# A change to a kernel

A Trainium2 kernel in Tile. Each change is traced through the code before it is run; then its result is given, and at the end why.

## The inputs

From the reference program:

~~~python
D_MODEL = 2048
BATCH = 1
SEQ = 256
DEPTH = 1
HEAD_DIM = 128
N_ATT_HEADS = D_MODEL // (2 * HEAD_DIM)
N_RET_HEADS = D_MODEL // (2 * HEAD_DIM)
D_ATT = N_ATT_HEADS * HEAD_DIM
D_RET = N_RET_HEADS * HEAD_DIM
D_MIX = D_ATT + D_RET
D_IN_PROJ = 3 * D_ATT + 4 * D_RET
DILATED_PATTERNS = ((128, 1), (512, 4), (2048, 16))
RET_CHUNK = 128
D_FF = -(-(8 * D_MODEL) // (3 * 256)) * 256
EPS = 1e-6
kernel_name = 'hybrid_dilated_attn_retention_block'
_drawn_inputs = setup_inputs
def setup_inputs(seed: int = 0) -> dict:
    key = jax.random.key(seed)
    ks = jax.random.split(key, 16)
    f32 = jnp.float32
    nrm = lambda k, shape, scale: jax.random.normal(k, shape, f32) * scale
    gain = lambda k, shape: 1.0 + 0.01 * jax.random.normal(k, shape, f32)
    base = np.log(-np.log(1.0 - 2.0 ** (-5.0 - np.arange(N_RET_HEADS)))).astype(np.float32)
    base = jnp.asarray(base)[None, :]
    return {
        'x': jax.random.normal(ks[0], (BATCH, SEQ, D_MODEL), f32),
        'norm_mix_w': gain(ks[1], (DEPTH, D_MODEL)),
        'w_in': nrm(ks[2], (DEPTH, D_MODEL, D_IN_PROJ), D_MODEL ** -0.5),
        'ret_decay_fwd': base + 0.05 * jax.random.normal(ks[3], (DEPTH, N_RET_HEADS), f32),
        'ret_decay_bwd': base + 0.05 * jax.random.normal(ks[4], (DEPTH, N_RET_HEADS), f32),
        'ret_norm_w': gain(ks[5], (DEPTH, D_RET)),
        'w_out': nrm(ks[6], (DEPTH, D_MIX, D_MODEL), D_MIX ** -0.5),
        'norm_ffn_w': gain(ks[7], (DEPTH, D_MODEL)),
        'w_gate': nrm(ks[8], (DEPTH, D_MODEL, D_FF), D_MODEL ** -0.5),
        'w_up': nrm(ks[9], (DEPTH, D_MODEL, D_FF), D_MODEL ** -0.5),
        'w_down': nrm(ks[10], (DEPTH, D_FF, D_MODEL), D_FF ** -0.5),
        'norm_final_w': gain(ks[11], (D_MODEL,)),
    }
def setup_inputs(seed=0):
    import zlib
    import numpy as np
    out = dict(_drawn_inputs(seed))
    spreads = {}
    factors = {'norm_mix_w': 5.845, 'ret_norm_w': 8.0, 'norm_ffn_w': 8.0, 'norm_final_w': 5.812}
    for name, (base, spread) in spreads.items():
        noise = np.random.default_rng([zlib.crc32(name.encode()), seed]).standard_normal(out[name].shape)
        drawn = base * np.exp(spread * noise) if base else spread * noise
        out[name] = __import__('jax').numpy.asarray(drawn.astype(out[name].dtype))
    for name, factor in factors.items():
        out[name] = (out[name] * factor).astype(out[name].dtype)
    return out
~~~

## The kernel

This version passes the check below.

~~~python
import math
from contextlib import ExitStack
import concourse.bass as bass
import concourse.tile as tile
from concourse import mybir
from concourse._compat import with_exitstack
from concourse.masks import make_identity
F32 = mybir.dt.float32
F32R = mybir.dt.float32r
AF = mybir.ActivationFunctionType
ALU = mybir.AluOpType
AX = mybir.AxisListType
P = 128
D = 2048
S = 256
DH = 128
NH = 8
FF = 5632
EPS = 1e-6
KT = D // P
CB = 256
PK = 8
SCALE = DH ** -0.5
NEG = -1e30
FH = FF // 2
KH = FH // P
def pieces_of(n_k):
    return [(k, min(PK, n_k - k)) for k in range(0, n_k, PK)]
@with_exitstack
def encoder_layer(ctx: ExitStack, tc: tile.TileContext, xT, wm, wf, wl, wr, dec_f, dec_b, tab, w_in, w_out, w_gu, w_dn, yT):
    nc = tc.nc
    const = ctx.enter_context(tc.tile_pool(name="const", bufs=1))
    rawp = ctx.enter_context(tc.tile_pool(name="rawp", bufs=3))
    wsp = ctx.enter_context(tc.tile_pool(name="wsp", bufs=5))
    actp = ctx.enter_context(tc.tile_pool(name="actp", bufs=22))
    resp = ctx.enter_context(tc.tile_pool(name="resp", bufs=8))
    tmp = ctx.enter_context(tc.tile_pool(name="tmp", bufs=10))
    acc = ctx.enter_context(tc.tile_pool(name="acc", bufs=3, space=bass.MemoryType.PSUM))
    psm = ctx.enter_context(tc.tile_pool(name="psm", bufs=2, space=bass.MemoryType.PSUM))
    def atile(name):
        return actp.tile([P, 2, 2, S], F32R, tag="act", name=name)
    def ttile(name):
        return tmp.tile([P, 2, S], F32, tag="tmp", name=name)
    def ps2(name):
        return acc.tile([P, 2, 2 * S], F32, tag="acc", name=name)
    def ps1(name):
        return psm.tile([P, 2 * S], F32, tag="psm", name=name)
    def split(dst, src, eng=None):
        nc.scalar.activation(dst[:, :, 0, :], src, AF.Copy)
        (eng or nc.vector).tensor_tensor(dst[:, :, 1, :], src, dst[:, :, 0, :].bitcast(F32), op=ALU.subtract)
    def bc(r):
        return r.unsqueeze(1).to_broadcast([P, 2, S])
    def load_piece(src, n, name):
        raw = rawp.tile([P, PK, CB], F32, tag="raw", name=f"raw_{name}")
        nc.sync.dma_start(raw[:, :n, :], src)
        out = []
        for k0 in range(0, n, 4):
            m = min(4, n - k0)
            ws = wsp.tile([P, 4, 2, CB], F32R, tag="ws", name=f"ws_{name}_{k0}")
            nc.scalar.activation(ws[:, :m, 0, :], raw[:, k0:k0 + m, :], AF.Copy)
            nc.vector.tensor_tensor(
                ws[:, :m, 1, :], raw[:, k0:k0 + m, :], ws[:, :m, 0, :].bitcast(F32), op=ALU.subtract
            )
            out += [(ws, j) for j in range(m)]
        return out
    def mm_feature(ps, ws, a, first, last):
        t, j = ws
        for f in range(2):
            nc.tensor.matmul(ps[:, f, :], t[:, j, 0, f * P:(f + 1) * P], a, start=first, stop=False)
            nc.tensor.matmul(ps[:, f, S:], t[:, j, 1, f * P:(f + 1) * P], a[:, 0, :], start=False, stop=last)
    def mm_token(ps, ws, a, first, last):
        t, j = ws
        for f in range(2):
            nc.tensor.matmul(ps[:, f, :], a[:, 0, f * P:(f + 1) * P], t[:, j, :, :], start=first, stop=False)
            nc.tensor.matmul(ps[:, f, CB:], a[:, 1, f * P:(f + 1) * P], t[:, j, 0, :], start=False, stop=last)
    def project(dram, a_tiles, name, by=mm_feature, ps=None, k=0, mid=None):
        ps = ps2(f"ps_{name}") if ps is None else ps
        for i, (src, n) in enumerate(dram):
            for ws in load_piece(src, n, f"{name}_{k}"):
                by(ps, ws, a_tiles[k], k == 0, k == len(a_tiles) - 1)
                k += 1
            if mid and i == 0:
                mid()
        return ps
    def add_parts(out, ps, name, scale=None):
        c = ttile(f"c_{name}")
        nc.scalar.activation(c, ps[:, :, S:], AF.Copy)
        nc.vector.tensor_tensor(out, ps[:, :, :S], c, op=ALU.add)
    nw = const.tile([P, 3 * KT + NH], F32, name="nw")
    nc.scalar.dma_start(nw[:, :KT], wm)
    ident = const.tile([P, P], F32, name="ident")
    make_identity(nc, ident)
    mean_d = const.tile([P, 1], F32, name="mean_d")
    nc.gpsimd.memset(mean_d, 1.0 / D)
    mean_h = const.tile([P, 1], F32, name="mean_h")
    nc.gpsimd.memset(mean_h, 1.0 / DH)
    mhalf = const.tile([P, 4], F32, name="mhalf")
    nc.gpsimd.memset(mhalf, -0.5)
    def rsqrt_rows(sq, mean, n, name):
        pm = ps1(f"pm_{name}")
        for i in range(n):
            nc.tensor.matmul(pm[:, i:i + 1], sq[:, i * P:(i + 1) * P], mean, start=True, stop=True)
        ms = tmp.tile([P, 4], F32, tag="ms", name=f"ms_{name}", bufs=2)
        nc.vector.tensor_scalar(ms[:, :n], pm[:, :n], EPS, None, op0=ALU.add)
        col = tmp.tile([P, 4], F32, tag="col", name=f"col_{name}", bufs=2)
        nc.gpsimd.tensor_tensor(col[:, :n], ms[:, :n], mhalf[:, :n], op=ALU.pow)
        pr = ps1(f"pr_{name}")
        for i in range(n):
            nc.tensor.transpose(pr[:, i * P:(i + 1) * P], col[:, i:i + 1].to_broadcast([P, P]), ident)
        return col, pr
    def norm_rows(sq2, name):
        sq = tmp.tile([P, S], F32, tag="sq1", name=f"sq1_{name}", bufs=1)
        nc.vector.tensor_tensor(sq, sq2[:, 0, :], sq2[:, 1, :], op=ALU.add)
        col, pr = rsqrt_rows(sq, mean_d, 2, name)
        cc = const.tile([P, 2], F32, name=f"rc_{name}")
        nc.vector.tensor_copy(cc, col[:, :2])
        rr = const.tile([P, S], F32, name=f"rr_{name}")
        nc.vector.tensor_copy(rr, pr[:, :S])
        return cc, rr
    def weigh_split(dst, src, w):
        for f in range(2):
            nc.scalar.activation(dst[:, f, 0, :], src[:, f, :], AF.Copy, scale=w[:, f:f + 1])
            nc.vector.scalar_tensor_tensor(
                dst[:, f, 1, :], src[:, f, :], w[:, f:f + 1], dst[:, f, 0, :].bitcast(F32),
                op0=ALU.mult, op1=ALU.subtract,
            )
    def sum_squares(accum, src, first, name):
        if first:
            nc.gpsimd.tensor_tensor(accum, src, src, op=ALU.mult)
        else:
            q = ttile(f"sq_{name}")
            nc.gpsimd.tensor_tensor(q, src, src, op=ALU.mult)
            nc.gpsimd.tensor_tensor(accum, accum, q, op=ALU.add)
    def block(w, b, n_k, cuts=None):
        out, k = [], 0
        for n in cuts or [n for _, n in pieces_of(n_k)]:
            out.append((w[b][:, k * CB:(k + n) * CB].rearrange("p (k c) -> p k c", c=CB), n))
            k += n
        return out
    xt, n1 = [], []
    sq_x = const.tile([P, 2, S], F32, name="sq_x")
    firsts = [(block(w_in, sec * 4, KT, [2] * (KT // 2)), ps2(f"ps_first{sec}")) for sec in range(2)]
    for c in range(KT // 2):
        t = resp.tile([P, 2, S], F32, tag="res", name=f"x_{c}")
        nc.sync.dma_start(t, xT[c])
        xt.append(t)
        a = atile(f"n1_{c}")
        weigh_split(a, t, nw[:, 2 * c:2 * c + 2])
        n1 += [a[:, f] for f in range(2)]
        for sec, (pcs, ps) in enumerate(firsts):
            (src, n), = pcs[c:c + 1]
            for f, ws in enumerate(load_piece(src, n, f"first{sec}_{c}")):
                mm_feature(ps, ws, n1[2 * c + f], c + f == 0, 2 * c + f == KT - 1)
        sum_squares(sq_x, t, c == 0, f"x{c}")
    nc.scalar.dma_start(nw[:, KT:2 * KT], wf)
    nc.scalar.dma_start(nw[:, 2 * KT:3 * KT], wl)
    nc.scalar.dma_start(nw[:, 3 * KT:], wr)
    tabs = const.tile([P, 4, 2, S], F32, name="tabs")
    nc.scalar.dma_start(tabs, tab)
    dist, lnc, ahead, behind = (tabs[:, i] for i in range(4))
    dec = const.tile([P, 2 * NH], F32, name="dec")
    nc.scalar.dma_start(dec[:, :NH], dec_f.partition_broadcast(P))
    nc.scalar.dma_start(dec[:, NH:], dec_b.partition_broadcast(P))
    rates = const.tile([P, 2 * NH], F32, name="rates")
    nc.scalar.activation(rates, dec, AF.Exp)
    r1 = norm_rows(sq_x, "x")
    def in_block(sec, j, name, by=mm_feature, mid=None):
        if j == 0 and sec < 2:
            return firsts[sec][1]
        return project(block(w_in, sec * 4 + j, KT), n1, name, by, mid=mid)
    def feature_parts(sec, j, name, mid=None):
        ps = in_block(sec, j, name, mid=mid)
        t = ttile(f"t_{name}")
        add_parts(t, ps, name)
        nc.gpsimd.tensor_tensor(t, t, bc(r1[1]), op=ALU.mult)
        a = atile(name)
        split(a, t)
        return a
    def token_parts(sec, j, name, mid=None):
        ps = in_block(sec, j, name, mm_token, mid=mid)
        t = ttile(f"t_{name}")
        c = ttile(f"c_{name}")
        for i in range(2):
            nc.scalar.activation(c[:, i, :], ps[:, i, CB:], AF.Copy, scale=r1[0][:, i:i + 1])
            nc.vector.scalar_tensor_tensor(
                t[:, i, :], ps[:, i, :CB], r1[0][:, i:i + 1], c[:, i, :], op0=ALU.mult, op1=ALU.add
            )
        a = atile(name)
        split(a, t)
        return a
    def halves(ps):
        return ps.rearrange("p (i t) -> p i t", i=2)
    def scores(q, k, f, name):
        ps = halves(ps1(f"ps_{name}"))
        for i in range(2):
            qh, ql = (q[:, f, u, i * P:(i + 1) * P] for u in range(2))
            nc.tensor.matmul(ps[:, i, :], qh, k[:, f, 0, :], start=True, stop=False)
            nc.tensor.matmul(ps[:, i, :], qh, k[:, f, 1, :], start=False, stop=False)
            nc.tensor.matmul(ps[:, i, :], ql, k[:, f, 0, :], start=False, stop=True)
        return ps
    def mix_values(v, pp, name):
        ps = halves(ps1(f"ps_{name}"))
        for f, p in enumerate(pp):
            for i in range(2):
                vh, vl = (v[:, i, u, f * P:(f + 1) * P] for u in range(2))
                nc.tensor.matmul(ps[:, f, :], vh, p[:, i, 0, :], start=i == 0, stop=False)
                nc.tensor.matmul(ps[:, f, :], vh, p[:, i, 1, :], start=False, stop=False)
                nc.tensor.matmul(ps[:, f, :], vl, p[:, i, 0, :], start=False, stop=i == 1)
        return ps
    mixed = [None] * KT
    todo = []
    def next_step():
        if todo:
            todo.pop(0)()
    def attention(j):
        q = feature_parts(0, j, f"qa{j}", next_step)
        next_step()
        k = feature_parts(1, j, f"ka{j}", next_step)
        next_step()
        ss = []
        def score():
            for f in range(2):
                h = 2 * j + f
                bias = ttile(f"ab{h}")
                nc.gpsimd.tensor_scalar(bias, dist, -(2.0 ** -(h + 1)), 0.0, op0=ALU.mult, op1=ALU.add)
                nc.gpsimd.tensor_tensor(bias, bias, lnc, op=ALU.add)
                ps = scores(q, k, f, f"sa{h}")
                s = ttile(f"s{h}")
                nc.vector.scalar_tensor_tensor(s, ps, SCALE, bias, op0=ALU.mult, op1=ALU.add)
                st = tmp.tile([P, 6], F32, tag="st", name=f"st{h}", bufs=4)
                nc.vector.tensor_reduce(st[:, 0:2], s, axis=AX.X, op=ALU.max, negate=True)
                for i in range(2):
                    nc.scalar.activation(
                        s[:, i, :], s[:, i, :], AF.Exp, bias=st[:, i:i + 1], accum_out=st[:, 2 + i:3 + i]
                    )
                nc.vector.reciprocal(st[:, 4:6], st[:, 2:4])
                for i in range(2):
                    nc.vector.tensor_scalar(s[:, i, :], s[:, i, :], st[:, 4 + i:5 + i], None, op0=ALU.mult)
                ss.append(s)
        v = token_parts(2, j, f"va{j}", score)
        pp = []
        def turn():
            for f in range(2):
                pt = halves(ps1(f"pt{2 * j + f}"))
                for i in range(2):
                    for u in range(2):
                        nc.tensor.transpose(
                            pt[:, i, u * P:(u + 1) * P], ss[f][:, u, i * P:(i + 1) * P], ident
                        )
                a = atile(f"p{2 * j + f}")
                split(a, pt)
                pp.append(a)
        def mix():
            ps = mix_values(v, pp, f"oa{j}")
            a = atile(f"ma{j}")
            split(a, ps)
            for f in range(2):
                mixed[2 * j + f] = a[:, f]
        todo.extend([turn, mix])
    def retention(j):
        q = feature_parts(3, j, f"qr{j}", next_step)
        next_step()
        k = feature_parts(4, j, f"kr{j}", next_step)
        next_step()
        pp = []
        def score():
            for f in range(2):
                h = 2 * j + f
                d = ttile(f"d{h}")
                nc.gpsimd.tensor_scalar(d, ahead, rates[:, h:h + 1], 0.0, op0=ALU.mult, op1=ALU.add)
                nc.vector.scalar_tensor_tensor(
                    d, behind, rates[:, NH + h:NH + h + 1], d, op0=ALU.mult, op1=ALU.add
                )
                nc.scalar.activation(d, d, AF.Exp)
                ps = scores(k, q, f, f"sr{h}")
                nc.vector.scalar_tensor_tensor(d, ps, SCALE, d, op0=ALU.mult, op1=ALU.mult)
                a = atile(f"r{h}")
                split(a, d)
                pp.append(a)
        v = token_parts(5, j, f"vr{j}", score)
        o = ttile(f"ort{j}")
        sq = ttile(f"orq{j}")
        def mix():
            ps = mix_values(v, pp, f"or{j}")
            nc.scalar.activation(o, ps, AF.Copy)
            nc.gpsimd.tensor_tensor(sq, o, o, op=ALU.mult)
        ps = in_block(6, j, f"gr{j}", mid=mix)
        g = ttile(f"g{j}")
        add_parts(g, ps, f"gr{j}")
        nc.gpsimd.tensor_tensor(g, g, bc(r1[1]), op=ALU.mult)
        nc.scalar.activation(g, g, AF.Silu)
        def close():
            _, pr = rsqrt_rows(sq.rearrange("p f t -> p (f t)"), mean_h, 4, f"r{j}")
            nc.vector.tensor_tensor(o, o, halves(pr), op=ALU.mult)
            for f in range(2):
                w = nw[:, 3 * KT + 2 * j + f:3 * KT + 2 * j + f + 1]
                nc.vector.scalar_tensor_tensor(o[:, f], o[:, f], w, g[:, f], op0=ALU.mult, op1=ALU.mult)
            a = atile(f"mr{j}")
            split(a, o)
            for f in range(2):
                mixed[NH + 2 * j + f] = a[:, f]
        todo.append(close)
    for j in range(NH // 2):
        attention(j)
    for j in range(NH // 2):
        retention(j)
    n2 = []
    sq_h = const.tile([P, 2, S], F32, name="sq_h")
    def close_out(ps, c):
        t = ttile(f"ho{c}")
        nc.scalar.activation(t, ps[:, :, S:], AF.Copy)
        nc.gpsimd.tensor_tensor(xt[c], xt[c], t, op=ALU.add)
        nc.vector.tensor_tensor(xt[c], ps[:, :, :S], xt[c], op=ALU.add)
        a = atile(f"n2_{c}")
        weigh_split(a, xt[c], nw[:, KT + 2 * c:KT + 2 * c + 2])
        n2.extend(a[:, f] for f in range(2))
        sum_squares(sq_h, xt[c], c == 0, f"h{c}")
    pcs = [block(w_out, c, KT) for c in range(KT // 2)]
    pss = [project(pcs[c][:1], mixed, f"o{c}", mid=next_step) for c in range(2)]
    for c in range(KT // 2):
        close_out(project(pcs[c][1:] if c < 2 else pcs[c], mixed, f"o{c}", ps=pss[c] if c < 2 else None,
                          k=PK if c < 2 else 0), c)
    sq_y = const.tile([P, 2, S], F32, name="sq_y")
    for half in range(2):
        h2 = []
        for b in range(FH // CB):
            fb = half * (FH // CB) + b
            pcs = [block(w_gu, 2 * fb + i, KT) for i in range(2)]
            if fb == 0:
                pss = [project(pcs[i][:1], n2, f"gu{i}") for i in range(2)]
                pss = [project(pcs[i][1:], n2, f"gu{i}", ps=pss[i], k=PK) for i in range(2)]
                r2 = norm_rows(sq_h, "h")
            else:
                pss = [project(pcs[i], n2, f"gu{2 * fb + i}") for i in range(2)]
            g = ttile(f"fg{fb}")
            add_parts(g, pss[0], f"g{fb}")
            nc.gpsimd.tensor_tensor(g, g, bc(r2[1]), op=ALU.mult)
            nc.scalar.activation(g, g, AF.Silu)
            u = ttile(f"fu{fb}")
            add_parts(u, pss[1], f"u{fb}")
            nc.gpsimd.tensor_tensor(g, g, bc(r2[1]), op=ALU.mult)
            nc.vector.tensor_tensor(g, g, u, op=ALU.mult)
            a = atile(f"h2_{fb}")
            split(a, g)
            h2 += [a[:, f] for f in range(2)]
        for c in range(KT // 2):
            ps = project(block(w_dn, half * (KT // 2) + c, KH), h2, f"d{half}_{c}")
            t = ttile(f"y{half}_{c}")
            nc.scalar.activation(t, ps[:, :, S:], AF.Copy)
            nc.gpsimd.tensor_tensor(xt[c], xt[c], t, op=ALU.add)
            nc.vector.tensor_tensor(xt[c], ps[:, :, :S], xt[c], op=ALU.add)
            if half:
                sum_squares(sq_y, xt[c], c == 0, f"y{c}")
                for f in range(2):
                    w = nw[:, 2 * KT + 2 * c + f:2 * KT + 2 * c + f + 1]
                    nc.scalar.activation(xt[c][:, f, :], xt[c][:, f, :], AF.Copy, scale=w)
    r3 = norm_rows(sq_y, "y")
    for c in range(KT // 2):
        nc.vector.tensor_tensor(xt[c], xt[c], bc(r3[1]), op=ALU.mult)
        nc.sync.dma_start(yT[c], xt[c])
def _tables(np):
    t = np.arange(S)[:, None]
    s = np.arange(S)[None, :]
    away = np.abs(t - s)
    count = (away <= 64).astype(np.int64) + (away % 4 == 0) + (away % 16 == 0)
    lnc = np.where(count > 0, np.log(np.maximum(count, 1)), NEG)
    ahead = -np.maximum(s - t, 0)
    behind = -np.maximum(t - s, 0)
    full = np.stack([away, lnc, ahead, behind]).astype(np.float32)
    return np.ascontiguousarray(full.reshape(4, 2, P, S).transpose(2, 0, 1, 3))
def kernel(**inputs):
    import numpy as np
    import concourse.bacc as bacc
    from concourse.bass_utils import run_bass_kernel_spmd as run
    def blocked(w):
        k, n = w.shape
        return w.reshape(k // P, P, n // CB, CB).transpose(2, 1, 0, 3).reshape(n // CB, P, k // P * CB)
    def by_feature(w):
        return np.ascontiguousarray(w.reshape(-1, P).T)
    g = {k: np.asarray(v) for k, v in inputs.items()}
    gate, up = blocked(g["w_gate"][0]), blocked(g["w_up"][0])
    down = g["w_down"][0]
    arrays = {
        "xT": np.ascontiguousarray(g["x"][0].T.reshape(KT // 2, 2, P, S).transpose(0, 2, 1, 3)),
        "wm": by_feature(g["norm_mix_w"][0]),
        "wf": by_feature(g["norm_ffn_w"][0]),
        "wl": by_feature(g["norm_final_w"]),
        "wr": by_feature(g["ret_norm_w"][0]),
        "dec_f": np.ascontiguousarray(g["ret_decay_fwd"][0]),
        "dec_b": np.ascontiguousarray(g["ret_decay_bwd"][0]),
        "tab": _tables(np),
        "w_in": np.ascontiguousarray(blocked(g["w_in"][0])),
        "w_out": np.ascontiguousarray(blocked(g["w_out"][0])),
        "w_gu": np.ascontiguousarray(np.stack([gate, up], 1).reshape(-1, P, KT * CB)),
        "w_dn": np.ascontiguousarray(np.concatenate([blocked(down[:FH]), blocked(down[FH:])])),
    }
    nc = bacc.Bacc("TRN2", target_bir_lowering=False, num_devices=1)
    args = [nc.dram_tensor(f"in_{k}", a.shape, F32, kind="ExternalInput").ap() for k, a in arrays.items()]
    out = nc.dram_tensor("out_yT", (KT // 2, P, 2, S), F32, kind="ExternalOutput").ap()
    with tile.TileContext(nc) as tc:
        encoder_layer(tc, *args, out)
    r = run(nc, [{f"in_{k}": a for k, a in arrays.items()}], core_ids=[0])
    y = r.results[0]["out_yT"]
    return np.ascontiguousarray(y.transpose(0, 2, 1, 3).reshape(D, S).T)[None]
~~~

## The check

Each version is built for the chip and then run in the instruction-level simulator with its race detector on. The run must end, and the outputs must be finite and agree with the reference within bounds. A version can fail by a data race, a semaphore race, a deadlock, NaN or inf, wrong values, a read of memory that it has not written, or a refusal by the build. The simulator fills memory that was never written with NaN and refuses most reads of bytes that still belong to an earlier tile. Tile gives a tile its slot at its first write; tiles of one tag take their slots in the order in which the code first writes them, while other ready work may be reordered; a deadlock over slots is found when the kernel is built. The race detector takes semaphore waits and drains, with what follows from them, as order. Queue order serves between TensorE's matmuls and transposes, except in the row-tile case below; on another engine it does not order a compute instruction's write after an earlier compute instruction's read, whatever the distance. It also counts as data races, when nothing orders them, two engines on one PSUM bank and 32-partition quadrant, reads included; two matmuls from different row tiles of one tiling mode into one bank and quadrant; and two Pool instructions in which different Q7 cores both read or both write the same 16 partitions, the cores being counted from each operand's start partition. A wait on an engine's compute instruction covers its earlier compute instructions. Most reads of SBUF or PSUM bytes last written under another tensor's name are refused, padding included.

## Change 1, to the kernel above

~~~diff
--- before.py
+++ after.py
@@ -27,7 +27,7 @@
 def pieces_of(n_k):
     return [(k, min(PK, n_k - k)) for k in range(0, n_k, PK)]
 @with_exitstack
-def encoder_layer(ctx: ExitStack, tc: tile.TileContext, xT, wm, wf, wl, wr, dec_f, dec_b, tab, w_in, w_out, w_gu, w_dn, yT):
+def encoder_layer(ctx: ExitStack, tc: tile.TileContext, xT, gains, gain_l, decay, tab, w_qk, w_in, w_out, w_gu, w_dn, yT, y_l):
     nc = tc.nc
     const = ctx.enter_context(tc.tile_pool(name="const", bufs=1))
     rawp = ctx.enter_context(tc.tile_pool(name="rawp", bufs=3))
@@ -50,13 +50,15 @@
         (eng or nc.vector).tensor_tensor(dst[:, :, 1, :], src, dst[:, :, 0, :].bitcast(F32), op=ALU.subtract)
     def bc(r):
         return r.unsqueeze(1).to_broadcast([P, 2, S])
-    def load_piece(src, n, name):
+    def wtile(name):
+        return wsp.tile([P, 4, 2, CB], F32R, tag="ws", name=name)
+    def load_piece(src, n, name, to=wtile, step=4):
         raw = rawp.tile([P, PK, CB], F32, tag="raw", name=f"raw_{name}")
         nc.sync.dma_start(raw[:, :n, :], src)
         out = []
-        for k0 in range(0, n, 4):
-            m = min(4, n - k0)
-            ws = wsp.tile([P, 4, 2, CB], F32R, tag="ws", name=f"ws_{name}_{k0}")
+        for k0 in range(0, n, step):
+            m = min(step, n - k0)
+            ws = to(f"ws_{name}_{k0}")
             nc.scalar.activation(ws[:, :m, 0, :], raw[:, k0:k0 + m, :], AF.Copy)
             nc.vector.tensor_tensor(
                 ws[:, :m, 1, :], raw[:, k0:k0 + m, :], ws[:, :m, 0, :].bitcast(F32), op=ALU.subtract
@@ -87,36 +89,42 @@
         nc.scalar.activation(c, ps[:, :, S:], AF.Copy)
         nc.vector.tensor_tensor(out, ps[:, :, :S], c, op=ALU.add)
     nw = const.tile([P, 3 * KT + NH], F32, name="nw")
-    nc.scalar.dma_start(nw[:, :KT], wm)
+    nc.scalar.dma_start(nw, gains)
     ident = const.tile([P, P], F32, name="ident")
     make_identity(nc, ident)
+    warm = ps1("warm")
+    for i in range(10):
+        nc.tensor.transpose(warm[:, :P], ident, ident)
+    begin = const.tile([P, 1], F32, name="begin")
+    nc.scalar.activation(begin, ident[:, :1], AF.Copy)
     mean_d = const.tile([P, 1], F32, name="mean_d")
     nc.gpsimd.memset(mean_d, 1.0 / D)
     mean_h = const.tile([P, 1], F32, name="mean_h")
     nc.gpsimd.memset(mean_h, 1.0 / DH)
     mhalf = const.tile([P, 4], F32, name="mhalf")
     nc.gpsimd.memset(mhalf, -0.5)
-    def rsqrt_rows(sq, mean, n, name):
+    def rsqrt_cols(sq, mean, n, name):
         pm = ps1(f"pm_{name}")
         for i in range(n):
             nc.tensor.matmul(pm[:, i:i + 1], sq[:, i * P:(i + 1) * P], mean, start=True, stop=True)
         ms = tmp.tile([P, 4], F32, tag="ms", name=f"ms_{name}", bufs=2)
         nc.vector.tensor_scalar(ms[:, :n], pm[:, :n], EPS, None, op0=ALU.add)
-        col = tmp.tile([P, 4], F32, tag="col", name=f"col_{name}", bufs=2)
-        nc.gpsimd.tensor_tensor(col[:, :n], ms[:, :n], mhalf[:, :n], op=ALU.pow)
+        col = const.tile([P, n], F32, name=f"col_{name}")
+        nc.gpsimd.tensor_tensor(col, ms[:, :n], mhalf[:, :n], op=ALU.pow)
+        return col
+    def on_rows(col, n, name):
         pr = ps1(f"pr_{name}")
         for i in range(n):
             nc.tensor.transpose(pr[:, i * P:(i + 1) * P], col[:, i:i + 1].to_broadcast([P, P]), ident)
-        return col, pr
-    def norm_rows(sq2, name):
+        return pr[:, :n * P]
+    def norm_cols(sq2, name):
         sq = tmp.tile([P, S], F32, tag="sq1", name=f"sq1_{name}", bufs=1)
         nc.vector.tensor_tensor(sq, sq2[:, 0, :], sq2[:, 1, :], op=ALU.add)
-        col, pr = rsqrt_rows(sq, mean_d, 2, name)
-        cc = const.tile([P, 2], F32, name=f"rc_{name}")
-        nc.vector.tensor_copy(cc, col[:, :2])
+        return rsqrt_cols(sq, mean_d, 2, name)
+    def norm_rows(col, name):
         rr = const.tile([P, S], F32, name=f"rr_{name}")
-        nc.vector.tensor_copy(rr, pr[:, :S])
-        return cc, rr
+        nc.vector.tensor_copy(rr, on_rows(col, 2, name))
+        return rr
     def weigh_split(dst, src, w):
         for f in range(2):
             nc.scalar.activation(dst[:, f, 0, :], src[:, f, :], AF.Copy, scale=w[:, f:f + 1])
@@ -131,42 +139,49 @@
             q = ttile(f"sq_{name}")
             nc.gpsimd.tensor_tensor(q, src, src, op=ALU.mult)
             nc.gpsimd.tensor_tensor(accum, accum, q, op=ALU.add)
-    def block(w, b, n_k, cuts=None):
-        out, k = [], 0
-        for n in cuts or [n for _, n in pieces_of(n_k)]:
-            out.append((w[b][:, k * CB:(k + n) * CB].rearrange("p (k c) -> p k c", c=CB), n))
-            k += n
-        return out
+    def block(w, b, n_k):
+        return [(w[b][:, k * CB:(k + n) * CB].rearrange("p (k c) -> p k c", c=CB), n) for k, n in pieces_of(n_k)]
     xt, n1 = [], []
     sq_x = const.tile([P, 2, S], F32, name="sq_x")
-    firsts = [(block(w_in, sec * 4, KT, [2] * (KT // 2)), ps2(f"ps_first{sec}")) for sec in range(2)]
+    firsts = [ps2(f"ps_first{i}") for i in range(2)]
+    raw = None
     for c in range(KT // 2):
         t = resp.tile([P, 2, S], F32, tag="res", name=f"x_{c}")
         nc.sync.dma_start(t, xT[c])
         xt.append(t)
+        if c % 2 == 0:
+            raw = rawp.tile([P, PK, CB], F32, tag="raw", name=f"raw_first{c}")
+        half = raw[:, c % 2 * 4:c % 2 * 4 + 4, :]
+        src = w_qk[c].rearrange("p (k c) -> p k c", c=CB)
+        step = 4 if c else 2
+        for k in range(0, 4, step):
+            nc.sync.dma_start(half[:, k:k + step], src[:, k:k + step])
         a = atile(f"n1_{c}")
         weigh_split(a, t, nw[:, 2 * c:2 * c + 2])
         n1 += [a[:, f] for f in range(2)]
-        for sec, (pcs, ps) in enumerate(firsts):
-            (src, n), = pcs[c:c + 1]
-            for f, ws in enumerate(load_piece(src, n, f"first{sec}_{c}")):
-                mm_feature(ps, ws, n1[2 * c + f], c + f == 0, 2 * c + f == KT - 1)
+        ws = wtile(f"ws_first{c}")
+        for k in range(0, 4, step):
+            w, r = ws[:, k:k + step], half[:, k:k + step]
+            nc.scalar.activation(w[:, :, 0, :], r, AF.Copy)
+            nc.vector.tensor_tensor(w[:, :, 1, :], r, w[:, :, 0, :].bitcast(F32), op=ALU.subtract)
+        for i in range(2):
+            for f in range(2):
+                mm_feature(firsts[i], (ws, 2 * i + f), n1[2 * c + f], c + f == 0, 2 * c + f == KT - 1)
         sum_squares(sq_x, t, c == 0, f"x{c}")
-    nc.scalar.dma_start(nw[:, KT:2 * KT], wf)
-    nc.scalar.dma_start(nw[:, 2 * KT:3 * KT], wl)
-    nc.scalar.dma_start(nw[:, 3 * KT:], wr)
     tabs = const.tile([P, 4, 2, S], F32, name="tabs")
-    nc.scalar.dma_start(tabs, tab)
+    nc.sync.dma_start(tabs, tab)
     dist, lnc, ahead, behind = (tabs[:, i] for i in range(4))
     dec = const.tile([P, 2 * NH], F32, name="dec")
-    nc.scalar.dma_start(dec[:, :NH], dec_f.partition_broadcast(P))
-    nc.scalar.dma_start(dec[:, NH:], dec_b.partition_broadcast(P))
+    nc.sync.dma_start(dec, decay.partition_broadcast(P))
+    gl = const.tile([P, CB], F32, name="gl")
+    nc.sync.dma_start(gl, gain_l.partition_broadcast(P))
     rates = const.tile([P, 2 * NH], F32, name="rates")
     nc.scalar.activation(rates, dec, AF.Exp)
-    r1 = norm_rows(sq_x, "x")
+    r1 = [norm_cols(sq_x, "x")]
+    r1.append(norm_rows(r1[0], "x"))
     def in_block(sec, j, name, by=mm_feature, mid=None):
         if j == 0 and sec < 2:
-            return firsts[sec][1]
+            return firsts[sec]
         return project(block(w_in, sec * 4 + j, KT), n1, name, by, mid=mid)
     def feature_parts(sec, j, name, mid=None):
         ps = in_block(sec, j, name, mid=mid)
@@ -289,9 +304,11 @@
         add_parts(g, ps, f"gr{j}")
         nc.gpsimd.tensor_tensor(g, g, bc(r1[1]), op=ALU.mult)
         nc.scalar.activation(g, g, AF.Silu)
+        cols = []
+        def measure():
+            cols.append(rsqrt_cols(sq.rearrange("p f t -> p (f t)"), mean_h, 4, f"r{j}"))
         def close():
-            _, pr = rsqrt_rows(sq.rearrange("p f t -> p (f t)"), mean_h, 4, f"r{j}")
-            nc.vector.tensor_tensor(o, o, halves(pr), op=ALU.mult)
+            nc.vector.tensor_tensor(o, o, halves(on_rows(cols[0], 4, f"r{j}")), op=ALU.mult)
             for f in range(2):
                 w = nw[:, 3 * KT + 2 * j + f:3 * KT + 2 * j + f + 1]
                 nc.vector.scalar_tensor_tensor(o[:, f], o[:, f], w, g[:, f], op0=ALU.mult, op1=ALU.mult)
@@ -299,7 +316,7 @@
             split(a, o)
             for f in range(2):
                 mixed[NH + 2 * j + f] = a[:, f]
-        todo.append(close)
+        todo.extend([measure, close])
     for j in range(NH // 2):
         attention(j)
     for j in range(NH // 2):
@@ -328,22 +345,24 @@
             pcs = [block(w_gu, 2 * fb + i, KT) for i in range(2)]
             if fb == 0:
                 pss = [project(pcs[i][:1], n2, f"gu{i}") for i in range(2)]
-                pss = [project(pcs[i][1:], n2, f"gu{i}", ps=pss[i], k=PK) for i in range(2)]
-                r2 = norm_rows(sq_h, "h")
+                project(pcs[0][1:], n2, "gu0", ps=pss[0], k=PK)
+                r2 = norm_cols(sq_h, "h")
+                project(pcs[1][1:], n2, "gu1", ps=pss[1], k=PK)
+                r2 = norm_rows(r2, "h")
             else:
                 pss = [project(pcs[i], n2, f"gu{2 * fb + i}") for i in range(2)]
             g = ttile(f"fg{fb}")
             add_parts(g, pss[0], f"g{fb}")
-            nc.gpsimd.tensor_tensor(g, g, bc(r2[1]), op=ALU.mult)
+            nc.gpsimd.tensor_tensor(g, g, bc(r2), op=ALU.mult)
             nc.scalar.activation(g, g, AF.Silu)
             u = ttile(f"fu{fb}")
             add_parts(u, pss[1], f"u{fb}")
-            nc.gpsimd.tensor_tensor(g, g, bc(r2[1]), op=ALU.mult)
+            nc.gpsimd.tensor_tensor(g, g, bc(r2), op=ALU.mult)
             nc.vector.tensor_tensor(g, g, u, op=ALU.mult)
             a = atile(f"h2_{fb}")
             split(a, g)
             h2 += [a[:, f] for f in range(2)]
-        for c in range(KT // 2):
+        for c in range(KT // 2 - half):
             ps = project(block(w_dn, half * (KT // 2) + c, KH), h2, f"d{half}_{c}")
             t = ttile(f"y{half}_{c}")
             nc.scalar.activation(t, ps[:, :, S:], AF.Copy)
@@ -354,10 +373,66 @@
                 for f in range(2):
                     w = nw[:, 2 * KT + 2 * c + f:2 * KT + 2 * c + f + 1]
                     nc.scalar.activation(xt[c][:, f, :], xt[c][:, f, :], AF.Copy, scale=w)
-    r3 = norm_rows(sq_y, "y")
-    for c in range(KT // 2):
-        nc.vector.tensor_tensor(xt[c], xt[c], bc(r3[1]), op=ALU.mult)
-        nc.sync.dma_start(yT[c], xt[c])
+    last = KT // 2 - 1
+    pt = halves(ps1("pt_last"))
+    for i in range(2):
+        for f in range(2):
+            nc.tensor.transpose(pt[:, i, f * P:(f + 1) * P], xt[last][:, f, i * P:(i + 1) * P], ident)
+    yl = const.tile([P, 2, CB], F32, name="yl")
+    nc.scalar.activation(yl, pt, AF.Copy)
+    ps = ps2("ps_last")
+    wss = []
+    sums = tmp.tile([P, 4], F32, tag="ms", name="sums", bufs=2)
+    facs = const.tile([P, 2], F32, name="facs")
+    def close_tokens(i):
+        nc.vector.tensor_tensor(yl[:, i, :], ps[:, i, :CB], yl[:, i, :], op=ALU.add)
+        q = ttile(f"ql{i}")
+        nc.scalar.activation(q[:, 0, :], yl[:, i, :], AF.Square, accum_out=sums[:, i:i + 1])
+        nc.vector.scalar_tensor_tensor(
+            sums[:, i:i + 1], sums[:, i:i + 1], 1.0 / D, base[:, i:i + 1], op0=ALU.mult, op1=ALU.add
+        )
+        nc.gpsimd.tensor_tensor(facs[:, i:i + 1], sums[:, i:i + 1], mhalf[:, :1], op=ALU.pow)
+    def put_tokens(i):
+        r = on_rows(facs[:, i:i + 1], 1, f"y{i}")
+        out = rawp.tile([P, PK, CB], F32, tag="raw", name=f"out{i}")
+        out = out.rearrange("p c (f t) -> p c f t", f=2)
+        c = 0
+        for n in (1, 2, 4):
+            for u in range(c, c + n):
+                nc.vector.tensor_tensor(
+                    out[:, u], xt[u][:, :, i * P:(i + 1) * P], r.unsqueeze(1).to_broadcast([P, 2, P]), op=ALU.mult
+                )
+            nc.sync.dma_start(yT[i][:, c:c + n], out[:, c:c + n])
+            c += n
+        nc.vector.scalar_tensor_tensor(
+            yl[:, i, :], yl[:, i, :], facs[:, i:i + 1], gl, op0=ALU.mult, op1=ALU.mult
+        )
+        nc.sync.dma_start(y_l[i], yl[:, i, :])
+    for i in range(2):
+        k = 0
+        if i == 0:
+            for src, n in block(w_dn, KT - 1, KH):
+                for ws in load_piece(src, n, f"last_{k}", atile, 2):
+                    wss.append(ws)
+                    k += 1
+        for k, (t, j) in enumerate(wss):
+            h = h2[k]
+            for u, v in ((0, 0), (0, 1), (1, 0)):
+                nc.tensor.matmul(
+                    ps[:, i, :CB], h[:, u, i * P:(i + 1) * P], t[:, j, v, :],
+                    start=k + u + v == 0, stop=k == KH - 1 and u == 1,
+                )
+            if i == 0 and k == KH // 2:
+                base = tmp.tile([P, 4], F32, tag="base", name="base", bufs=1)
+                nc.vector.tensor_tensor(sq_y[:, 0, :], sq_y[:, 0, :], sq_y[:, 1, :], op=ALU.add)
+                pm = ps1("pm_y")
+                for f in range(2):
+                    nc.tensor.matmul(pm[:, f:f + 1], sq_y[:, 0, f * P:(f + 1) * P], mean_d, start=True, stop=True)
+                nc.vector.tensor_scalar(base[:, :2], pm[:, :2], EPS, None, op0=ALU.add)
+            if i == 1 and k == KH // 2:
+                put_tokens(0)
+        close_tokens(i)
+    put_tokens(1)
 def _tables(np):
     t = np.arange(S)[:, None]
     s = np.arange(S)[None, :]
@@ -380,25 +455,32 @@
     g = {k: np.asarray(v) for k, v in inputs.items()}
     gate, up = blocked(g["w_gate"][0]), blocked(g["w_up"][0])
     down = g["w_down"][0]
+    w_in = np.ascontiguousarray(blocked(g["w_in"][0]))
     arrays = {
         "xT": np.ascontiguousarray(g["x"][0].T.reshape(KT // 2, 2, P, S).transpose(0, 2, 1, 3)),
-        "wm": by_feature(g["norm_mix_w"][0]),
-        "wf": by_feature(g["norm_ffn_w"][0]),
-        "wl": by_feature(g["norm_final_w"]),
-        "wr": by_feature(g["ret_norm_w"][0]),
-        "dec_f": np.ascontiguousarray(g["ret_decay_fwd"][0]),
-        "dec_b": np.ascontiguousarray(g["ret_decay_bwd"][0]),
+        "gains": np.concatenate(
+            [by_feature(g[n][0]) for n in ("norm_mix_w", "norm_ffn_w")]
+            + [by_feature(g["norm_final_w"]), by_feature(g["ret_norm_w"][0])], 1
+        ),
+        "gain_l": np.ascontiguousarray(g["norm_final_w"][D - CB:]),
+        "decay": np.concatenate([g["ret_decay_fwd"][0], g["ret_decay_bwd"][0]]),
         "tab": _tables(np),
-        "w_in": np.ascontiguousarray(blocked(g["w_in"][0])),
+        "w_qk": np.ascontiguousarray(
+            w_in[[0, 4]].reshape(2, P, KT // 2, 2 * CB).transpose(2, 1, 0, 3).reshape(KT // 2, P, 4 * CB)
+        ),
+        "w_in": w_in,
         "w_out": np.ascontiguousarray(blocked(g["w_out"][0])),
         "w_gu": np.ascontiguousarray(np.stack([gate, up], 1).reshape(-1, P, KT * CB)),
         "w_dn": np.ascontiguousarray(np.concatenate([blocked(down[:FH]), blocked(down[FH:])])),
     }
     nc = bacc.Bacc("TRN2", target_bir_lowering=False, num_devices=1)
     args = [nc.dram_tensor(f"in_{k}", a.shape, F32, kind="ExternalInput").ap() for k, a in arrays.items()]
-    out = nc.dram_tensor("out_yT", (KT // 2, P, 2, S), F32, kind="ExternalOutput").ap()
+    outs = [
+        nc.dram_tensor(n, d, F32, kind="ExternalOutput").ap()
+        for n, d in (("out_yT", (2, P, KT // 2 - 1, 2, P)), ("out_yl", (2, P, CB)))
+    ]
     with tile.TileContext(nc) as tc:
-        encoder_layer(tc, *args, out)
+        encoder_layer(tc, *args, *outs)
     r = run(nc, [{f"in_{k}": a for k, a in arrays.items()}], core_ids=[0])
-    y = r.results[0]["out_yT"]
-    return np.ascontiguousarray(y.transpose(0, 2, 1, 3).reshape(D, S).T)[None]
+    y = r.results[0]["out_yT"].transpose(0, 4, 2, 3, 1).reshape(S, D - CB)
+    return np.concatenate([y, r.results[0]["out_yl"].reshape(S, CB)], 1)[None]
~~~

### Trace

1. Hunks in order.
- Signature: merged inputs, new `w_qk`, second output `y_l`.
- `load_piece`: takes an allocator `to` and a `step` (tag `ws` or `act`).
- Setup: one DMA fills `nw`; ten transposes into `warm` (tag `psm`); new const `begin`.
- Norm helpers: `col` moves from `tmp` to const as `col_{name}`; `rc_*` removed.
- First loop: one `raw` tile serves two trips; one `ws` tile per trip; new const `gl` [128,256].
- `retention`: `close` becomes `measure` and `close` on `todo`.
- FFN: `r2` built in two stages; half 1 stops at `c=6`.
- Tail: token-major last block; const `yl` [128,2,256] and `facs`; `base`, `sums`; eleven `act` weight tiles; `out` in tag `raw`; `rr_y` removed.
- Host: new layouts.

2. First loop. `w_qk[c]` is ordered (section i, k-tile 2c+f, column), so its k index is `2*i+f`, matching `(ws, 2 * i + f)`. At c=0, `step=2`: two DMAs fill `raw[:,0:2]` and `raw[:,2:4]`. At c=1 one DMA fills `raw[:,4:8]`. At c=7 `half` is rows 4:8 of `raw_first6`. Each split reads only the rows its own trip loaded. `start` is true only at c=f=0 and `stop` at k=15. `gains` is 16+16+16+8=56 columns, the width of `nw`.

3. `warm` and `begin`. `warm` is written by TensorE alone and has no reader, so its slot frees after the tenth transpose. These writes use the full array, so no row tiles are involved. `begin` reads `ident[:, :1]`, which `make_identity` writes earlier.

4. Does `todo` drain before `mixed` is read? Each `retention` calls `next_step` four times before adding two items, so the earlier `measure` and `close` run inside it. After j=3 the queue holds two items. The line `pss = [project(pcs[c][:1], mixed, ..., mid=next_step) for c in range(2)]` pops both. Those pieces read `mixed[0..7]` only, and `mixed[14]`, `mixed[15]` are set before k=8 starts.

5. Do the `act` slots suffice in the tail? FH/CB = 11 `h2` tiles of half 1 stay live until the last matmul. KH=22 gives pieces 8, 8, 6; at step 2 that is 4+4+3 = 11 weight tiles, also live to the end. The 8 `n2` tiles are last read by the gate/up projection of fb=21, which precedes the tail. The need is 11+11 = 22, equal to `bufs=22`: it fits with no slot spare. The shape [128,2,2,256] takes `ws[:, :2, 0, :]` because CB = S.

6. PSUM in the tail. `ps_last` is [128,2,512] fp32, so `ps[:, 0]` and `ps[:, 1]` are separate 2 KiB banks. Each receives 66 matmuls, with `start` only at k=u=v=0 and `stop` at k=21, u=1. The Trainium skill, "PSUM — Partial Sum Buffer", states that a first matmul clears the written-bits of its own bank only. `pm_y` and `pr_y0` sit in `psm` banks and cannot disturb either group. `close_tokens(0)` reads bank 0 while TensorE writes bank 1. Only `[:CB]` is read, which the matmuls wrote. In `psm`, `pt_last` frees after the copy to `yl` and `pm_y` after `base`, so two slots serve.

7. Values in the tail. `xt[7]` holds residual plus half 0; its transpose gives `yl[token, i, f*128+p]`. `block(w_dn, 15, KH)` is half 1, c=7. `sq_y` sums blocks 0..6 before their gain; `base` is that sum over D plus EPS, one token per partition. `sums` adds the last block's squares over D, which completes the mean over 2048 features. `base` is written at i=0, k=11, ahead of `close_tokens(0)`; `facs[:,0]` is written before `put_tokens(0)` at i=1, k=11. The groups (1,2,4) cover u=0..6, and each DMA reads only rows just written. The multiply has one PSUM input, `r`; the Pool `pow` has SBUF operands only. The host transpose (0,4,2,3,1) gives token i*128+t, feature c*256+f*128+p, the layout of `xT`.

8. Does the new const data fit in SBUF? The Trainium skill, "SBUF — State Buffer", gives 224 KiB per partition less 16 KiB of descriptor scratch, about 208 KiB = 212,992 B. Bytes per partition, unchanged large tags:
- `raw` 3×8192 = 24,576
- `ws` 5×8192 = 40,960
- `act` 22×4096 = 90,112
- `res` 8×2048 = 16,384
- `tmp` 10×2048 = 20,480
- `sq1` 1,024
- subtotal 193,536

Const in the passing version: `tabs` 8192, three `sq_*` 6144, three `rr_*` 3072, `ident` 512, `nw` 224, together 18,144, giving 211,680. Small tiles padded to 32 B: `mean_d`, `mean_h`, `mhalf` 96; three `rc_*` 96; `dec`, `rates` 128; `ms` 64; `col` 64; `st` 128; together 576. The passing total is 212,256 B, only 736 B under the limit.

9. The change in bytes. Removed: `rr_y` 1024, `rc_*` 96, tag `col` 64, together 1,184. Added: `gl` 1024, `yl` 2048, `begin` 32, six `col_*` (x, h, r0..r3) 192, `facs` 32, `base` 32, together 3,360; `sums` reuses tag `ms`. Net +2,176 gives 214,432 B, which is 1,440 B over. Without any padding the passing total is 212,016 and the net growth 2,100, giving 214,116, still 1,124 B over. All pools are entered on `ctx` and stay open to the end, and no `bufs` was lowered in the diff, so nothing returns the space.

10. Could tiles with different `name=` share one tag and shrink the sum? The tag rule of `tile()` is not among the printed lines. Steps 8 and 9 assume one slot per name. If tags followed the variable name instead, `rr`, `cc` and `col` would each hold one slot. The passing total would be 212,256 − 2,048 − 64 = 210,144. The change would remove 32+64 and add 1024+2048+4×32 = 3,200, giving 213,248, again above 212,992. In that reading `col_x`, read until `token_parts(5, 3)`, would also block `col_r0`, but space is exceeded under both readings.

11. Weighing. Indices, accumulation flags, `todo` order, the 22 `act` slots and the tail arithmetic all close. The SBUF sum does not: the passing kernel leaves under 1 KiB, and `yl` with `gl` adds about 2 KiB net. This is met at build, on every schedule, before any instruction is simulated. The doubt is the exact limit, which the skill gives as approximate; a limit some 1.5 KiB higher would let the kernel through, and it would then be expected to pass. The forecast is a refusal by the build for lack of SBUF space.

Verdict before the run: the build refuses it (chance of passing: 20 in 100).

### Result

The version was refused by the build.

~~~text
ValueError: Not enough space for pool "tmp" with 21.21875 kb per partition, max_allocated=0 in MemoryType.SB. There was 19.65625 kb per partition left
  Pool allocated at kernel.py:37
  line 483, in kernel: encoder_layer(tc, *args, *outs)
~~~

## Trying a fix

Steps 8 and 9 found it. Pool `tmp` is 20480+1024+64+128+32 = 21,728 B, the message's 21.21875 kb; 19.65625 kb left is 20,128 B. The excess is 1,600 B. `yl` costs 2,048 B while equally shaped `sq_x` is dead after `norm_cols(sq_x, "x")`.

~~~diff
--- before.py
+++ after.py
@@ -379,5 +379,5 @@
         for f in range(2):
             nc.tensor.transpose(pt[:, i, f * P:(f + 1) * P], xt[last][:, f, i * P:(i + 1) * P], ident)
-    yl = const.tile([P, 2, CB], F32, name="yl")
+    yl = sq_x
     nc.scalar.activation(yl, pt, AF.Copy)
     ps = ps2("ps_last")
~~~

Const shrinks by 2,048 B against an excess of 1,600 B, so `tmp` fits with 448 B left. `yl` covers all of `sq_x`, whose last read feeds `col_x` long before the tail, and Tile orders the copy from `pt_last` after it, so no new wait cycle arises. The remaining risk is a fault that the refusal hid: the 22 `act` slots are exactly filled in the tail, and `psm` has two. Both counts close. Chance of passing: 87 in 100.

The patched version passed the check.

The run confirms that reusing `sq_x` as `yl` brings the pools within SBUF and that the tail then passes; the patched version was not run on a chip. For the check the patch cures the fault: a dead buffer is reused, and no part of the change is given up. The one new order puts the write of `yl` after the last uses of `sq_x`, which the tail follows anyway. `sq_h` is also dead there and would serve.

## Why change 1 failed

The message gives the rule: a pool needs its full size from what the earlier pools left. Before the change, `const` took 18,464 B and the whole kernel 212,256 B, which left 576 B under the limit of 212,832 B that the message implies. Only that margin protected the kernel, and the change's net growth of 2,176 B exceeds it.

On a chip. The build refuses this version, so no program exists and nothing reaches a chip.

The trace in hindsight. The forecast was right. Steps 8 and 9 decided it; their totals, 212,256 and 214,432 B, recount correctly and fit the message.

The limit was off: step 8 took "212,992 B", but the message implies a limit 160 B lower, below the approximate figure of the Trainium skill, "SBUF — State Buffer". So "only 736 B under" is 576 B, and step 9's "1,440 B over" is 1,600 B. Its unpadded figure, "1,124 B over", rests on the same limit, and the size of `tmp` in the message is the padded one. The message does not show whether the 160 B are a lower limit or space taken outside the printed tiles.

Step 10 rested on the unprinted tag rule, and the size of `tmp` does not settle it, since every tile there has an explicit tag. The pass of the patched version bears out one slot per name: there `col_x` is still to be read in `token_parts(5, 3)` when `col_r0` is written, which one shared slot would block. Step 11's doubt about a higher limit is closed. The patched version keeps the tail's computation, so its pass bears out steps 2 to 7, including 22 of 22 `act` slots.

To carry over. When a change adds tiles to pools that are open together and the old SBUF total is near 208 KiB per partition, add up every tag in bytes before and after. Tiles with different names and no explicit tag in a `bufs=1` pool each keep a slot, so a new tile whose lifetime does not overlap that of an old one at least as large can reuse it.
